# A change to a kernel

A Trainium2 kernel in raw Bass. Each change is traced through the code before it is run; then its result is given, and at the end why.

## The inputs

From the reference program:

~~~python
D_MODEL = 1024
BATCH = 1
SEQ = 512
DEPTH = 2
N_MIXERS = 2
N_GDN_LAYERS = (DEPTH + N_MIXERS - 1) // N_MIXERS
N_MLA_LAYERS = DEPTH // N_MIXERS
GDN_HEADS = 8
GDN_HEAD_DIM = 128
GDN_KEY_DIM = GDN_HEADS * GDN_HEAD_DIM
GDN_VALUE_DIM = GDN_HEADS * GDN_HEAD_DIM
GDN_CONV = 4
GDN_CHUNK = 64
GDN_IN = 2 * GDN_KEY_DIM + 2 * GDN_VALUE_DIM + 2 * GDN_HEADS
MLA_HEADS = 8
MLA_NOPE = 128
MLA_ROPE = 64
MLA_V = 128
MLA_Q_RANK = 384
MLA_KV_RANK = 256
MLA_IN = MLA_Q_RANK + MLA_KV_RANK + MLA_ROPE
ROPE_THETA = 10000.0
Q_BLOCK = 128
D_FF = ((8 * D_MODEL + 3 * 256 - 1) // (3 * 256)) * 256
N_MOD = 6
EPS = 1e-6
CHUNK = 64
MEM_LEN = 256
NEG_INF = -1e30
A_Q_HEADS = 8
A_KV_HEADS = 2
A_HEAD_DIM = 64
A_WINDOW = 128
A_WIN_CHUNKS = A_WINDOW // CHUNK
A_WIDTH = A_Q_HEADS * A_HEAD_DIM
B_HEADS = 4
B_KEY_DIM = 128
B_VAL_DIM = 128
B_WIDTH = B_HEADS * B_VAL_DIM
ROT_BASE = 10000.0
C_WIDTH = D_MODEL
C_CONV = 3
X_HEADS = 4
X_HEAD_DIM = D_MODEL // X_HEADS
ODD_IN = 4 * C_WIDTH
def setup_inputs(seed=0):
    out = dict(first_inputs(seed))
    for name, value in second_inputs(seed + 1).items():
        if name != "x":
            out[name + "_2"] = value
    return out
def setup_inputs(seed=0):
    import zlib
    import numpy as np
    out = dict(_drawn_inputs(seed))
    spreads = {}
    factors = {'gdn_norm_g': 3.212,
     'mla_q_norm_g': 8.0,
     'mla_kv_norm_g': 6.393,
     'e_norm_2': 5.453,
     'e_sink_2': 64.0,
     'o_norm_2': 17.451,
     'o_conv_b_2': 64.0,
     'c_norm_2': 8.0,
     'c_mem_norm_2': 8.0,
     'final_norm_2': 29.912}
    for name, (base, spread) in spreads.items():
        noise = np.random.default_rng([zlib.crc32(name.encode()), seed]).standard_normal(out[name].shape)
        drawn = base * np.exp(spread * noise) if base else spread * noise
        out[name] = __import__('jax').numpy.asarray(drawn.astype(out[name].dtype))
    for name, factor in factors.items():
        out[name] = (out[name] * factor).astype(out[name].dtype)
    return out
~~~

## The kernel

This version passes the check below. Parts that the changes do not touch are left out, as marked.

~~~python
from contextlib import ExitStack, contextmanager
import numpy as np
import concourse.bass as bass
from concourse import mybir
ALU = mybir.AluOpType
ACT = mybir.ActivationFunctionType
AX_X = mybir.AxisListType.X
F32 = mybir.dt.float32
F32R = mybir.dt.float32r
I32 = mybir.dt.int32
P = 128
T = 512
TT = T // P
D = 1024
KD = D // P
# ... lines 16 to 22 left out
LN_EXP = "natural_log_exp_and_others"
CHUNK = 64
HALF = 64
TABLES = ["ident", "ones", "upto", "decay_neg", "strict", "causal_neg", "band_neg0", "band_neg1"]
HALF_TABLES = ["ident64"] + [f"level{n}" for n in range(6)]
def tables():
    i = np.arange(P)
    row, col = i[:, None], i[None, :]
# ... lines 31 to 40 left out
    row, col = i[:, None] % HALF, i[None, 0:HALF]
# ... lines 42 to 46 left out
    square = np.concatenate([np.asarray(t[name], np.float32) for name in TABLES + HALF_TABLES], 1)
# ... lines 48 to 60 left out
    cols = np.stack([np.tile(inv_rope, 4),
                     np.tile(np.repeat(np.array([1.0, -1.0], f), 32), 2)], 1).astype(f)
# ... lines 63 to 73 left out
SLAB0, USE0 = {}, {}
_s = _u = 0
for _name, _n in PLAN:
    SLAB0[_name], USE0[_name] = _s, _u
# ... lines 78 to 81 left out
SUM0 = [0] + [6 * r for r in range(9)]
SS0 = [0] + [KD + 2 * r for r in range(9)]
# ... lines 84 to 89 left out
ADA_ROWS = 2
ADA_HEAD = 8
ADA_ORDER = (0, 4, 1, 5, 2, 6, 3, 7)
ADA_LAYER = 6 * D // (ADA_ROWS * P)
# ... lines 94 to 104 left out
    def settle(self, n=None):
        self.eng.wait_ge(self.sem, self.off + self.base + (self.n if n is None else n))
# ... lines 107 to 116 left out
def build(nc, a, out):
    ctx = ExitStack()
    with ctx:
        def sb(name, shape, dt=F32):
            return ctx.enter_context(nc.sbuf_tensor(name, shape, dt))
        def sem(name):
            return ctx.enter_context(nc.semaphore(name))
        xT = sb("xT", [P, KD, T])
# ... lines 125 to 128 left out
        RA = sb("RA", [P, 24, T], F32R)
        yH, yL = RA[:, 0:8], RA[:, 8:16]
# ... lines 131 to 133 left out
        WIDE = sb("WIDE", [P, 8, T])
        adaw = [WIDE[:, 4 * n:4 * n + 4].rearrange("p (r a) t -> p r (a t)", r=ADA_ROWS) for n in range(2)]
        cbc = sb("cbc", [P, D])
        A = sb("A", [P, 18, T])
# ... lines 138 to 140 left out
        sq = sb("sq", [P, 2, T])
# ... lines 142 to 145 left out
        tab = sb("tab", [P, len(TABLES) * P + len(HALF_TABLES) * HALF])
        def table(name):
            if name in HALF_TABLES:
                at = len(TABLES) * P + HALF_TABLES.index(name) * HALF
                return tab[:, at:at + HALF]
            n = TABLES.index(name)
            return tab[:, n * P:(n + 1) * P]
        ident, ones = table("ident"), table("ones")
        vec = sb("vec", [P, 2 * P])
        at, col = 0, {}
# ... lines 156 to 165 left out
        cols2 = sb("cols2", [P, 2])
        bc8 = sb("bc8", [P, 3, 8])
        cw = sb("cw", [P, 24, 4])
# ... lines 169 to 172 left out
        S = sb("S", [P, 2, P])
        mx, nm, esum, rinv = sb("mx", [P, 2]), sb("nm", [P, 2]), sb("esum", [P, 2]), sb("rinv", [P, 2])
        mss = sb("mss", [P, 4])
        emx, enm, esk, ers = (sb(n, [P, 2, 2]) for n in ("emx", "enm", "esk", "ers"))
        chunk_decay = sb("chunk_decay", [P, 8])
        pick = sb("pick", [P, 8], F32R)
        gate_row = RA[0:64, 14:16]
# ... lines 180 to 182 left out
        acc = [ctx.enter_context(nc.psum_tensor(f"bank{n}", [P, T], F32)) for n in range(2)]
        mid = ctx.enter_context(nc.psum_tensor("mid", [P, 5, T], F32))
        B7 = ctx.enter_context(nc.psum_tensor("bank7", [P, T], F32))
        SS, B3, B4, B6, B5 = (mid[:, n] for n in range(5))
# ... lines 187 to 193 stand in the diff
        def square_at(k, squares, bank, banked):
            return bank if banked and 0 < k < KD - 1 else squares[:, 0 if k else 1, :]
        cqH, cqL, ckH, ckL = RA[:, 16:19], RA[:, 19:22], RA[:, 22:24], RA[:, 6:8]
        rope_cos, rope_sin, kr = A[:, 16], A[:, 17], A[:, 5]
        qn, qr, kn = (A[:, 0:2], WIDE[:, 2:4]), (A[:, 2], WIDE[:, 4]), (A[:, 3:5], WIDE[:, 5:7])
# ... lines 199 to 204 stand in the diff
        e_q, e_g, e_k, e_v = (A[:, 6], A[:, 0]), (A[:, 7], A[:, 1]), (A[:, 4], A[:, 5]), A[:, 2]
        r_q, r_g, r_k, r_v, r_tok = (A[:, 3], WIDE[:, 0]), (A[:, 15], WIDE[:, 1]), A[:, 12], A[:, 13], A[:, 14]
        r_masked = (cbc[:, 0:T], cbc[:, T:2 * T])
# ... lines 208 to 214 left out
        w_split = sem("w_split")
        slab_done = sem("slab_done")
        taken = [sem(f"taken{n}") for n in range(2)]
        ada_loaded = [sem(f"ada_loaded{n}") for n in range(3)]
        ada_summed, c_in = sem("ada_summed"), sem("c_in")
        tab_in = sem("tab_in")
        small_in, x_in, vec_in, par_in, wide_in, mem_in = (
            sem(n) for n in ("small_in", "x_in", "vec_in", "par_in", "wide_in", "mem_in"))
        turned, turned_out = sem("turned"), sem("turned_out")
        act_own, dve_own, pool_own = sem("act_own"), sem("dve_own"), sem("pool_own")
        x_ready, sq_ready, ss_done = sem("x_ready"), sem("sq_ready"), sem("ss_done")
        sq_summed = sem("sq_summed")
        fsq_ready, fsq_summed, fss_done, fvar_ready = (sem(n) for n in ("fsq_ready", "fsq_summed", "fss_done", "fvar_ready"))
        late_ready, pre_silu, post_silu = sem("late_ready"), sem("pre_silu"), sem("post_silu")
        rstd_ready, t_ready, hh_ready, h_ready = sem("rstd_ready"), sem("t_ready"), sem("hh_ready"), sem("h_ready")
        yt_ready, yh_ready, y_ready = sem("yt_ready"), sem("yh_ready"), sem("y_ready")
# ... lines 231 to 233 left out
        sil_ready, u_ready, vec_ready, f_norm = sem("sil_ready"), sem("u_ready"), sem("vec_ready"), sem("f_norm")
        l_sc, l_nm, l_exp, l_pn, l_tr, l_pt, l_pv = (
            sem(n) for n in ("l_sc", "l_nm", "l_exp", "l_pn", "l_tr", "l_pt", "l_pv"))
# ... lines 237 to 240 left out
        x_memt, x_memp, x_memhi, x_vp, x_vtok, x_pv = (sem(f"x_{n}") for n in ("memt", "memp", "memhi", "vp", "vtok", "pv"))
        kv_out, kv_in, kv_copied = sem("kv_out"), sem("kv_in"), sem("kv_copied")
        out_done, scaled_out = sem("out_done"), [sem(f"scaled_out{t}") for t in range(TT)]
        otok = A[:, 8:16].rearrange("p (t a) c -> p t (a c)", t=TT)
# ... lines 245 to 251 left out
        def slab_view(t, kc, cols=P):
# ... lines 253 to 259 left out
        def by_cols(w, cols=P):
            return w.rearrange("(k p) (n c) -> n p k c", p=P, c=cols)
        @block.sync
        def _(sp):
# ... lines 264 to 267 left out
            def load_ada(n):
                slot = ada_use(n)[0]
                if n >= 3:
                    sp.wait_ge(ada_summed, n - 2 if n < ADA_HEAD else n - 1)
                of = ADA_ORDER[n] if n < ADA_HEAD else n
                rows = a["ada_t"][of // ADA_LAYER].rearrange("(n r p) k -> n p r k", p=P, r=ADA_ROWS)
                sp.dma_start(adaw[slot], rows[of % ADA_LAYER]).then_inc(ada_loaded[slot], 16)
            vkv0 = by_cols(a["c_wkv_2"][0])
            def load_kv(n):
                s = SLAB0["m0"] + n if n < 8 else SLAB0[f"kv{n // 2 - 4}"] + n % 2
                i, j = divmod(n, 4)
                load(s, vkv0[2 * i + j + 8 if j < 2 else 2 * i + j - 2], KD)
# ... lines 280 to 291 left out
            def ffn_loads(f):
                gate, up = by_cols(a["ffn_w_gate"][f]), by_cols(a["ffn_w_up"][f])
                for part, (k0, n) in enumerate(PARTS):
                    s0 = SLAB0[f"f{f}{part}up"]
                    for i in range(n):
# ... lines 297 to 300 left out
                        if f == 0:
                            for group in range(ADA_EDGE[k0 + i], ADA_EDGE[k0 + i + 1]):
                                load_ada(group)
                    residual_loads(f"f{f}{part}down", a["ffn_w_down"][f][k0 * P:(k0 + n) * P, :], n)
# ... lines 305 to 343 stand in the diff
            for n in range(8, 12):
                load_kv(n)
            head_ada(7)
            residual_loads("gdn_out", a["gdn_w_out"][0], KD)
# ... lines 348 to 386 left out
            for r in range(2):
# ... lines 388 to 409 left out
                if r == 0:
                    v = by_cols(a["o_w_in_2"][0])
                    for i in range(0, 8):
                        for j in range(4):
# ... lines 414 to 420 stand in the diff
        @block.gpsimd
        def _(pool):
            def split(s, n):
                raw, high, low = stage[s % 2], wH[s % WSLOTS], wL[s % WSLOTS]
                pool.wait_ge(w_loaded[s % 2], (s // 2 + 1) * 16)
                if s >= WSLOTS:
                    pool.wait_ge(slab_done, s - WSLOTS + 1)
                pool.tensor_scalar(high[:, 0:n], raw[:, 0:n], 1.0, 0.0, ALU.mult, ALU.add).then_inc(w_high, 1)
# ... lines 429 to 447 left out
        def _(pe):
# ... lines 449 to 452 left out
            def halves(s, kc=KD, cols=P):
                return slab_view(wH[s % WSLOTS], kc, cols), slab_view(wL[s % WSLOTS], kc, cols)
# ... lines 455 to 462 left out
            def slab(s, slot, uses, xh, xl, kc=KD, n=T):
                pe.wait_ge(w_split, s + 1)
                free(slot, uses)
                product(acc[slot], s, xh, xl, kc, n).then_inc(slab_done, 1)
# ... lines 467 to 497 left out
            def final_squares():
# ... lines 499 to 501 left out
                pe.matmul(B7[:], ones, tb[:, 0, :], start=False, stop=True).then_inc(fss_done, 1)
            def summed_squares(r):
                pe.wait_ge(sq_summed, SUM0[r] + 6)
                pe.matmul(SS[:], ones, sq[:, 1, :], start=True, stop=False).then_inc(ss_done, 1)
                pe.wait_ge(sq_ready, KD * r + KD)
                pe.matmul(SS[:], ones, sq[:, 0, :], start=False, stop=True).then_inc(ss_done, 1)
            def out_turn(k):
                pe.wait_ge(f_norm, k + 1)
# ... lines 510 to 522 stand in the diff
                    for j in range(2):
                        if first and j == 0:
                            pe.wait_ge(w_split, s0 + 1)
                            free(0, u0 // 2)
                            for k in range(kc):
                                pe.wait_ge(ready, count - kc + k + 1)
# ... lines 529 to 541 left out
                    summed_squares(r)
            def memory(r, n):
# ... lines 544 to 551 stand in the diff
                        mm = pe.transpose(mem_banks[r][n][:, k * MEM + t * P:k * MEM + (t + 1) * P],
                                          mtok[:, t, f * P:(f + 1) * P], ident)
                mm.then_inc(x_memp, 1)
            def ffn(f, r):
                for part, (k0, n) in enumerate(PARTS):
                    name = f"f{f}{part}up"
                    s0, u0 = SLAB0[name], USE0[name]
# ... lines 559 to 567 left out
            pe.transpose(B3[:, 0:P], A[:, 16, 0:P], ident)
# ... lines 569 to 576 stand in the diff
                    slab(SLAB0[name] + j, j % 2, USE0[name] // 2 + j // 2, memH, memL, n=MEM)
            def x_turn(ks):
                for k in ks:
                    if k >= 2:
                        pe.wait_ge(x_ready, k - 1)
                    turn_over(x_banks[k % 2], [xtok[:, t, k * P:(k + 1) * P] for t in range(TT)]).then_inc(turned, 1)
            def norm_squares(ks):
# ... lines 584 to 600 stand in the diff
                pe.wait_ge(h_ready, k + 1)
                both = RA[:, 0, 32 * k:32 * k + P]
                pe.matmul(B3[:], both, hH[:, k, :], start=k == 0, stop=False)
                mm = pe.matmul(B3[:], both, hL[:, k, :], start=False, stop=k == KD - 1)
# ... lines 605 to 639 left out
            def out_step(name, n, k, ready):
                s, u = SLAB0[name], USE0[name] // 2
                if n == 0:
                    pe.wait_ge(w_split, s + 2)
                    free(0, u)
                    free(1, u)
                pe.wait_ge(y_ready, ready)
                for j in range(2):
                    h, l = (w[:, k, :] for w in halves(s + j))
                    pe.matmul(acc[j][:], h, yH[:, k, :], start=n == 0, stop=False)
                    pe.matmul(acc[j][:], h, yL[:, k, :], start=False, stop=False)
# ... lines 651 to 672 stand in the diff
                            at = b ^ (t % 2 & take)
# ... lines 674 to 734 left out
                for t in range(TT):
# ... lines 736 to 746 left out
                    if t < TT - 1:
                        pe.matmul(B5[:, c], kdec[:, c], vn[:, c], start=True, stop=True).then_inc(g["s_ps"], 1)
                    mm = pe.matmul(B6[:, c], vn[:, c], attn[:, c], start=t == 0, stop=True)
                mm.then_inc(g["o_ps"], 1)
# ... lines 751 to 760 stand in the diff
            gate_sums()
# ... lines 762 to 764 left out
            for i in range(0, 7):
# ... lines 766 to 771 stand in the diff
                if n > 2:
                    pe.wait_ge(kv_copied, 2 * n - 4)
                for j in range(2):
                    s = SLAB0[f"kv{n}"] + j
                    pe.wait_ge(w_split, s + 1)
                    product((B3, B7)[j], s, memH, memL, n=MEM).then_inc(slab_done, 1)
# ... lines 778 to 784 left out
            def latent(i, steps):
                s = SLAB0["mla"] + i * 3
                for c in steps:
                    item, k = divmod(c, 3) if c < 9 else (3 + (c - 9) // 2, (c - 9) % 2)
                    b, uses = latent_use(i, item)
# ... lines 790 to 879 left out
                latent_pair(i)
# ... lines 881 to 889 stand in the diff
            def attend(base, units, score, widths, pv, fill=None):
                for u in range(units + 2):
                    if u < units:
                        pe.wait_ge(exp_done, base + u + 1)
                        score(u, (B3, B4)[u % 2]).then_inc(sc_ready, 1)
# ... lines 895 to 969 left out
            def e_window(i):
                cuts = (4, 4, 4) if i < 3 else (3, 3, 2)
                j, at = i - 1, 0
                def fill(n):
                    pair_chunks(SLAB0[f"e_w{i}"], USE0[f"e_w{i}"] // 2, range(at, at + n))
                    return at + n
                for t in range(TT):
# ... lines 977 to 1001 left out
                    elif t == 3:
# ... lines 1003 to 1030 stand in the diff
                pe.wait_ge(x_memt, r * 8 + 8)
                qx, vx = A[:, 0:2], A[:, 3].rearrange("p (a b) -> p a b", a=2)
# ... lines 1033 to 1038 left out
                def turn(i, ahead):
                    n = 2 if r == 0 else 6
                    s0, u0 = SLAB0[f"x{r}"] + i * n, USE0[f"x{r}"] // 2 + i * n // 2
# ... lines 1042 to 1063 left out
                    def pv(u):
                        if u < TT - 2:
                            return
                        cols = slice(0, (TT - 1) * P) if u == TT - 2 else slice((TT - 1) * P, T)
# ... lines 1068 to 1077 left out
                    def fill(w):
                        if ahead:
                            pair_chunks(s1, u1, range(edge[w], edge[w + 1]))
                        if r == 0 and w == 0:
                            pe.wait_ge(y_ready, 24 + 2 * i)
                            values_turn()
                        if not ahead:
                            for k in ((0, 1), (2,), (3, 4), (5,))[w]:
                                out_step(f"x{r}_out", k, k, 24 + 16 * r + k + 1)
# ... lines 1087 to 1091 left out
                first_pair(f"x{r}", SLAB0[f"x{r}"] + 2 * r, USE0[f"x{r}"] // 2 + r, lambda: summed_squares(RUN_OF[f"x{r}"]))
                if r:
                    memory_slabs(SLAB0["x1"] + 4, USE0["x1"] // 2 + 2, range(2))
# ... lines 1095 to 1103 stand in the diff
                slab(SLAB0["o"] + j, j % 2, USE0["o"] // 2 + 1, hH, hL)
            for i in range(1, 8):
                for j in range(4):
# ... lines 1107 to 1118 stand in the diff
            act.sem_inc(exp_done, 2)
            act.sem_inc(pt_ready, 2)
            def inv_sqrt(ready, count, out, in_, mean, times=1.0, load=True):
                if load:
                    act.preload_act_table_set(LN_EXP)
                act.wait_ge(ready, count)
                own(act.activation(out, in_, ACT.Ln, scale=mean, bias=EPS))
                own.settle()
                return act.activation(out, out, ACT.Exp, scale=-0.5, bias=float(np.log(times)))
            def rstd_of(r, out=rstd[:]):
                inv_sqrt(ss_done, SS0[r + 1], out, SS[:], 1.0 / D).then_inc(rstd_ready, 1)
            def norm(which, shift, load=True, kv=None):
# ... lines 1131 to 1133 left out
                for i in range(0, KD // 2):
# ... lines 1135 to 1138 left out
                    if kv is not None and i < 2:
                        kv_copies(kv, (i,))
            def residual(name, r, gain=None, final=None, out=False):
# ... lines 1142 to 1155 stand in the diff
                    act.activation(square_at(k, sq, B3, final is not None), xT[:, k, :], ACT.Square).then_inc(sq_ready, 1)
                    if final is not None:
# ... lines 1158 to 1163 stand in the diff
                act.wait_ge(turned, 9 + k + 1)
                act.activation(otok[:, :, k * P:(k + 1) * P], (B4, B5)[k % 2][:].rearrange("p (t c) -> p t c", c=P),
                               ACT.Copy).then_inc(turned_out, 1)
# ... lines 1167 to 1192 left out
            def memory_high(r, n):
                act.wait_ge(x_memp, r * 4 + n + 1)
                for k in range(2):
                    f = 2 * n + k
                    act.activation(memH[:, f], mem_banks[r][n][:, k * MEM:(k + 1) * MEM], ACT.Copy,
                                   scale=col[f"cm{r}"][:, f:f + 1]).then_inc(x_memhi, 1)
            def ffn(f, r):
                for part, (k0, n) in enumerate(PARTS):
                    s0, u0 = SLAB0[f"f{f}{part}up"], USE0[f"f{f}{part}up"] // 2
                    for i in range(n):
                        copy_sum(0, s0 + i * 2, A[:, 0], ACT.Silu)
                        act.wait_ge(taken[1], u0 + i + 2)
                        act.activation(uH[:, i, :], A[:, 1], ACT.Copy).then_inc(sil_ready, 1)
                        if f == 0 and part == 2 and i == 4:
                            act.wait_ge(m["ang"], 2)
# ... lines 1208 to 1226 stand in the diff
                for j in js:
                    copy_sum(j % 2, SLAB0["m0"] + j, early_kv[:, j], n=MEM)
            def early_spill(half):
                for b in range(2):
# ... lines 1231 to 1240 stand in the diff
                    if k >= 2:
                        act.wait_ge(ss_done, k - 1)
                    act.activation(sq[:, k % 2, :], xT[:, k, :], ACT.Square).then_inc(sq_ready, 1)
            def kv_copies(n, js=range(2)):
                for j in js:
# ... lines 1246 to 1248 left out
                    else:
                        act.wait_ge(slab_done, SLAB0[f"kv{n}"] + j + 1)
                        act.activation(to, (B3, B7)[j][:, 0:MEM], ACT.Copy).then_inc(kv_copied, 1)
            def first_high(ks):
                for k in ks:
# ... lines 1254 to 1275 stand in the diff
                row, b, of = (k_, q, vraw)[j], j % 2, (1, 0, 2)[j]
                act.wait_ge(slab_done, SLAB0["gdn"] + i * 4 + j + 1)
                if i:
                    act.wait_ge(*((g["ktr"], i), (g["qd"], i), (g["vtr"], i))[j])
                act.activation(row, acc[b][:], ACT.Copy, scale=cw[:, of * 8 + i, 3:4]).then_inc(g["row"], 1)
# ... lines 1281 to 1544 left out
            def cross(r):
# ... lines 1546 to 1549 left out
                def turn(i):
# ... lines 1551 to 1554 left out
                    for c in range(2):
                        act.wait_ge(x_pv, r * 8 + i * 2 + c + 1)
                        high_y(0, i * 2 + c, (SS, B7)[c][:])
# ... lines 1558 to 1563 stand in the diff
            YT_SKIP[0] = 16
            memory_load()
            memory_rows(1)
            for i in range(0, 8):
# ... lines 1568 to 1570 left out
                act.activation(A[:, 2], A[:, 2], ACT.Silu).then_inc(post_silu, 1)
                high_y(32 + i, i)
                if 3 <= i < 7:
# ... lines 1574 to 1583 stand in the diff
        def _(dve):
            own = Own(dve, dve_own)
            for b in range(2):
                dve.sem_inc(taken[b], 1)
# ... lines 1588 to 1593 left out
            def ada_sum(n, rows=range(ADA_ROWS)):
                slot, uses = ada_use(n)
# ... lines 1596 to 1628 left out
            def residual(name, gate, r=None, gain=None, norm=None, final=False):
                s0, u0 = SLAB0[name], USE0[name]
                def add_square(k):
                    if r is not None and 1 <= k < KD - 1:
                        dve.wait_ge(sq_ready, KD * r + k + 1)
                        if k >= 2:
                            dve.wait_ge(sq_summed, SUM0[r] + k - 1)
                        dve.tensor_tensor(sq[:, 1, :], sq[:, 1, :], square_at(k, sq, B3, final), ALU.add).then_inc(sq_summed, 1)
                def add_final(k):
                    if final and 1 <= k < KD - 1:
                        dve.wait_ge(fsq_ready, k + 1)
                        if k >= 2:
# ... lines 1641 to 1649 stand in the diff
                        dve.wait_ge(hh_ready, KD * NORM_OF[norm] + k + 1)
                        if final:
                            dve.tensor_tensor(hL[:, k, :], (B5, B6)[k % 2], hH[:, k, :].bitcast(F32), ALU.subtract).then_inc(h_ready, 1)
# ... lines 1653 to 1694 left out
            def ffn(f):
                for part, (k0, n) in enumerate(PARTS):
                    s0, u0 = SLAB0[f"f{f}{part}up"], USE0[f"f{f}{part}up"] // 2
# ... lines 1698 to 1717 left out
            own(dve.memset(zeros8[:], 0.0))
# ... lines 1719 to 1729 stand in the diff
                dve.wait_ge(ada_summed, 2 * pair + 2)
                own(dve.scalar_tensor_tensor(out=gainA[:, 0, cols], in0=modT[:, 8 + 2 * pair:10 + 2 * pair], scalar=1.0,
                                             in1=col["mix0"][:, cols], op0=ALU.add, op1=ALU.mult))
# ... lines 1733 to 1738 left out
                for k in ks:
                    dve.wait_ge(hh_ready, k + 1)
                    dve.scalar_tensor_tensor(out=hL[:, k, :], in0=(B4, B7)[k % 2][:], scalar=modT[:, k:k + 1],
# ... lines 1742 to 1750 stand in the diff
                first_norm(pair)
            for pair in range(2, 4):
# ... lines 1753 to 1758 stand in the diff
            gs, attn = (gs0, gs1), dec
            gl = chunk_decay
            def halves(t):
                return t.rearrange("p (t c) -> p t c", c=HALF)
# ... lines 1763 to 1809 left out
                dve.tensor_tensor(halves(XTs), on_tiles(table("ident64"), HALF), halves(XTs), ALU.subtract).then_inc(g["xt"], 1)
# ... lines 1811 to 2192 left out
            for i in range(0, 8):
# ... lines 2194 to 2214 left out
                low_y(32 + i, i)
                if 3 <= i < 7:
# ... lines 2217 to 2222 stand in the diff
                dve.tensor_scalar(otok[:, t], otok[:, t], mss[:, t:t + 1], None, ALU.mult).then_inc(scaled_out[t], 1)
def pieces_of(x, bits=8, n=4):
    out = []
    for _ in range(n):
        scale = 2.0 ** (bits - 1 - np.floor(np.log2(x)))
# ... lines 2228 to 2261 left out
    square, wide, cols = tables()
# ... lines 2263 to 2271 left out
~~~

## The check

Each version is built for the chip and then run in the instruction-level simulator with its race detector on. The run must end, and the outputs must be finite and agree with the reference within bounds. A version can fail by a data race, a semaphore race, a deadlock, NaN or inf, wrong values, a read of memory that it has not written, or a refusal by the build. The simulator fills memory that was never written with NaN and refuses most reads of bytes that still belong to an earlier tile.

## Change 1, to the kernel above

~~~diff
--- before.py
+++ after.py
@@ -187,7 +187,7 @@
         B34, B56 = mid[:, 1:3], mid[:, 3:5]
         rstd, tn = B6, (B4, B5)
         c_bank, x_banks = mid[:, 3:5].rearrange("p a c -> p (a c)"), (B3, B4)
-        mem_banks = ((B3, B7, B4, SS), (B3, B7, B3, B7))
+        mem_banks = ((B7, SS, B3, B4), (B3, B7, B3, B7))
         kv_tile = tuple(tb[:, n % 2] for n in range(4))
         x0_k, x0_v = (A[:, 2], A[:, 7], A[:, 10], A[:, 11]), (A[:, 4], A[:, 12], A[:, 13], A[:, 14])
         late, late2 = A[:, 17], A[:, 16]
@@ -199,6 +199,13 @@
         vt = tuple(v.rearrange("p a (b c) -> p (a b) c", c=2 * P) for v in (A[:, 6:8], WIDE[:, 0:2]))
         l_prob = (A[:, 8:10], A[:, 10:12])
         l_pT = tuple(v.rearrange("p a c -> p (a c)") for v in (A[:, 12:14], A[:, 14:16]))
+        out_bank = {"gdn_out": SS, "mla_out": B3, "e_out": B3, "x0_out": B3, "o_out": B3, "x1_out": B3}
+        def out_use(name, k):
+            if name not in out_bank or k < 2:
+                return acc[k % 2], k % 2, k // 2
+            if k == 2:
+                return out_bank[name], 1, 1
+            return (acc[1], 1, k // 2) if k % 2 == 0 else (acc[0], 0, k // 2)
         def latent_use(i, item):
             n = 7 * i + item
             return n % 2, USE0["mla"] // 2 + n // 2
@@ -305,39 +312,46 @@
             sp.dma_start(tab[:, 0:2 * P], a["square"][:, 0:2 * P]).then_inc(small_in, 16)
             sp.dma_start(A[:, 16, 0:P], a["vectors"][0:P, :]).then_inc(vec_in, 16)
             sp.dma_start(A[0:VEC_ROWS - P, 17, 0:P], a["vectors"][P:VEC_ROWS, :]).then_inc(vec_in, 16)
+            sp.dma_start(A[:, 0:8].rearrange("p (t a) c -> p t (a c)", t=TT),
+                         a["x"][0].rearrange("(t p) d -> p t d", p=P)).then_inc(x_in, 16)
             sp.dma_start(A[:, 8:12].rearrange("p (t a) c -> p t (a c)", t=2),
                          a["mem_2"][0].rearrange("(t p) d -> p t d", p=P)).then_inc(mem_in, 16)
             for j in range(2):
                 load_kv(j)
+            load_ada(0)
             win = a["gdn_w_in"][0]
             for j in range(2):
                 sp.dma_start(ab_raw[:, 4 * j:4 * j + 4],
                              win[512 * j:512 * (j + 1), 4 * D:4 * D + 16].rearrange("(k p) c -> p k c", p=P)).then_inc(g["ab_in"], 16)
-            sp.dma_start(tab[:, 2 * P:], a["square"][:, 2 * P:]).then_inc(tab_in, 16)
-            sp.dma_start(cols2[:], a["cols"]).then_inc(tab_in, 16)
+            load_kv(2)
+            load_ada(1)
+            load_kv(3)
+            sp.wait_ge(m["mem"], 1)
+            load_ada(2)
+            load_kv(4)
+            load_ada(3)
+            load_kv(5)
+            load_ada(4)
+            load_kv(6)
+            load_ada(5)
+            load_kv(7)
+            load_ada(6)
+            sp.dma_start(cw[:], a["gdn_conv_w"][0].rearrange("(n p) c -> p n c", p=P)).then_inc(par_in, 16)
             sp.dma_start(bc8[:, 0, :], a["gdn_a_log"].broadcast_to((P, 8))).then_inc(par_in, 16)
             sp.dma_start(bc8[:, 1, :], a["gdn_dt_bias"].broadcast_to((P, 8))).then_inc(par_in, 16)
             sp.dma_start(bc8[:, 2, :], a["e_sink_2"].broadcast_to((P, 8))).then_inc(par_in, 16)
-            sp.dma_start(cw[:], a["gdn_conv_w"][0].rearrange("(n p) c -> p n c", p=P)).then_inc(par_in, 16)
-            load_kv(2)
-            load_kv(3)
-            load_ada(3)
-            load_kv(4)
-            load_ada(4)
-            load_kv(5)
-            load_ada(5)
-            load_kv(6)
-            load_ada(6)
-            load_kv(7)
-            load_ada(7)
             vin = by_cols(win[:, 0:4 * D])
-            def head_slabs(i):
-                for j in range(4):
+            def head_slabs(i, js=range(4)):
+                for j in js:
                     load(SLAB0["gdn"] + i * 4 + j, vin[i + 8 * (1, 0, 2, 3)[j]], KD)
             def head_ada(i):
                 for n in range(ADA_HEAD + (3 * i + 1) // 2, ADA_HEAD + (3 * i + 4) // 2):
                     load_ada(n)
-            head_slabs(0)
+            head_slabs(0, range(2))
+            load_ada(7)
+            sp.dma_start(tab[:, 2 * P:], a["square"][:, 2 * P:]).then_inc(tab_in, 16)
+            sp.dma_start(cols2[:], a["cols"]).then_inc(tab_in, 16)
+            head_slabs(0, range(2, 4))
             for i in range(0, 7):
                 head_slabs(i + 1)
                 head_ada(i)
@@ -414,7 +428,7 @@
                             load(SLAB0["o"] + i * 4 + j, v[i + 8 * j], KD)
                     residual_loads("o_out", a["o_w_out_2"][0], KD)
             rows = out[0].rearrange("(t p) d -> t p d", p=P)
-            for t in range(TT):
+            for t in (2, 0, 3, 1):
                 sp.wait_ge(scaled_out[t], 1)
                 sp.dma_start(rows[t], otok[:, t]).then_inc(out_done, 16)
             sp.wait_ge(out_done, 16 * TT)
@@ -510,13 +524,18 @@
                 if k >= 2:
                     pe.wait_ge(turned_out, k - 1)
                 turn_over((B4, B5)[k % 2], [A[:, k, t * P:(t + 1) * P] for t in range(TT)]).then_inc(turned, 1)
-            def out_squares():
-                pe.wait_ge(sq_summed, SUM0[8] + 6)
-                pe.wait_ge(sq_ready, KD * 8 + KD)
+            def out_squares(j):
+                if j:
+                    pe.wait_ge(sq_summed, SUM0[8] + 6)
+                else:
+                    pe.wait_ge(sq_ready, KD * 8 + KD)
                 for t in range(TT):
-                    for j in (1, 0):
-                        mm = pe.matmul(SS[:, t:t + 1], sq[:, j, t * P:(t + 1) * P], ones[:, 0:1], start=j == 1, stop=j == 0)
-                mm.then_inc(ss_done, 2)
+                    mm = pe.matmul((SS, B7)[j][:, t:t + 1], sq[:, j, t * P:(t + 1) * P], ones[:, 0:1], start=True, stop=True)
+                mm.then_inc(ss_done, 1)
+            def behind_x1(k):
+                if k == KD - 2:
+                    out_squares(1)
+                out_turn(k)
             def residual(name, xh, xl, kc, ready, count, r=None, behind=None):
                 s0, u0 = SLAB0[name], USE0[name]
                 def turn(i, first=False):
@@ -544,8 +563,11 @@
                 mtok = A[:, 8:12].rearrange("p (t a) c -> p t (a c)", t=2)
                 if n == 0:
                     pe.wait_ge(m["mem"], r + 1)
-                if r and n >= 2:
-                    pe.wait_ge(x_memt, r * 8 + 2 * n - 2)
+                if n >= 2:
+                    if r:
+                        pe.wait_ge(x_memt, r * 8 + 2 * n - 2)
+                    else:
+                        pe.wait_ge(x_ready, KD)
                 for k in range(2):
                     for t in range(2):
                         f = 2 * n + k
@@ -569,8 +591,10 @@
             rows = VEC_ROWS - P
             pe.transpose(B3[:, P:VEC_ROWS], A[0:rows, 17, 0:P], ident[0:rows, 0:rows]).then_inc(turned, 1)
             pe.wait_ge(vec_ready, 1)
-            for n in range(4):
-                memory(0, n)
+            pe.wait_ge(c_in, 17)
+            for n in range(2):
+                mm = pe.matmul(c_bank[:, n * T:(n + 1) * T], ones[0:1, :], cbc[0:1, n * T:(n + 1) * T], start=True, stop=True)
+            mm.then_inc(m["c"], 1)
             xtok = A[:, 0:8].rearrange("p (t a) c -> p t (a c)", t=TT)
             def kv_slabs(name, js):
                 for j in js:
@@ -584,17 +608,16 @@
                 for k in ks:
                     pe.wait_ge(sq_ready, k + 1)
                     pe.matmul(SS[:], ones, sq[:, k % 2, :], start=k == 0, stop=k == KD - 1).then_inc(ss_done, 1)
+            pe.wait_ge(x_in, 16)
+            x_turn(range(KD))
+            for n in range(4):
+                memory(0, n)
             pe.wait_ge(x_memt, 8)
             kv_slabs("m0", (0,))
-            pe.wait_ge(x_in, 16)
-            x_turn(range(4))
+            norm_squares(range(4))
             kv_slabs("m0", (1,))
-            x_turn(range(4, KD))
-            kv_slabs("m0", (2,))
-            norm_squares(range(4))
-            kv_slabs("m0", (3,))
             norm_squares(range(4, KD))
-            kv_slabs("m0", range(4, 8))
+            kv_slabs("m0", range(2, 8))
             pe.wait_ge(pool_own, 1)
             pe.wait_ge(g["ab_lo"], 1)
             for k in range(KD):
@@ -651,22 +674,35 @@
                     mm = pe.matmul(acc[j][:], l, yH[:, k, :], start=False, stop=n == KD - 1)
                     if n == KD - 1:
                         mm.then_inc(slab_done, 1)
+            def out_third(name, n, k, ready):
+                s, bank = SLAB0[name] + 2, out_bank[name]
+                if n == 0:
+                    pe.wait_ge(w_split, s + 1)
+                pe.wait_ge(y_ready, ready)
+                h, l = (w[:, k, :] for w in halves(s))
+                pe.matmul(bank, h, yH[:, k, :], start=n == 0, stop=False)
+                pe.matmul(bank, h, yL[:, k, :], start=False, stop=False)
+                mm = pe.matmul(bank, l, yH[:, k, :], start=False, stop=n == KD - 1)
+                if n == KD - 1:
+                    mm.then_inc(slab_done, 1)
             def out_rest(name, behind=None):
-                for i in range(1, KD // 2):
-                    for j in range(2):
-                        slab(SLAB0[name] + i * 2 + j, j, USE0[name] // 2 + i, yH, yL)
-                        if behind:
-                            if i * 2 + j == 2:
-                                behind(0)
-                            behind(i * 2 + j - 1)
+                for n in range(3, KD):
+                    _, b, uses = out_use(name, n)
+                    slab(SLAB0[name] + n, b, USE0[name] // 2 + uses, yH, yL)
+                    if behind:
+                        for k in {3: (0, 1), 4: (2, 3)}.get(n, (n - 1,)):
+                            behind(k)
             def head(i, ahead):
-                def fill(first, end, step=None, kv=None):
+                def fill(first, end, step=None, kv=None, third=()):
                     if ahead:
                         head_sums(i + 1, range(first, end))
                     elif kv is not None:
                         kv_slabs(f"kv{kv // 2}", (kv % 2,))
                     elif step is not None:
                         out_step("gdn_out", step, step, step + 1)
+                    if not ahead:
+                        for k in third:
+                            out_third("gdn_out", k, k, k + 1)
                 def blocks(out, lhs, left, rhs, right, take, put, bs=(0, 1)):
                     for t in range(TT):
                         for b in bs:
@@ -751,10 +787,10 @@
                 if ahead:
                     head_squares(i + 1)
                     head_rows(i + 1)
-                fill(28, 30)
+                fill(28, 30, third=(0, 1))
                 pe.wait_ge(g["osq"], i + 1)
                 pe.matmul(B4[:], ones, osq, start=True, stop=True).then_inc(g["oss"], 1)
-                fill(30, 32, 6)
+                fill(30, 32, 6, third=(2, 3, 4))
             head_sums(0, range(KD, KD + 2))
             gates_of_tokens()
             head_sums(0, range(KD + 2, 2 * KD + 3))
@@ -766,6 +802,8 @@
                 head(i, True)
             head(7, False)
             out_step("gdn_out", 7, 7, 8)
+            for k in range(5, KD):
+                out_third("gdn_out", k, k, k + 1)
             out_rest("gdn_out")
             summed_squares(1)
             def kv_beside(n):
@@ -881,9 +919,15 @@
             out_step("mla_out", 4, 4, 8 + 5)
             latent_turn(4 * TT - 1)
             out_step("mla_out", 5, 5, 8 + 6)
+            pe.wait_ge(l_exp, 4 * TT)
+            for k in (0, 1):
+                out_third("mla_out", k, k, 8 + k + 1)
             latent_values(4 * TT - 1)
+            out_third("mla_out", 2, 2, 8 + 3)
             for k in (6, 7):
                 out_step("mla_out", k, k, 8 + k + 1)
+            for k in range(3, KD):
+                out_third("mla_out", k, k, 8 + k + 1)
             out_rest("mla_out")
             summed_squares(3)
             ffn(1, 4)
@@ -1003,28 +1047,32 @@
                         ret_turn(i)
             for i in range(0, 4):
                 e_window(i)
-            def e_out(n):
+            def e_out(n, step=out_step):
                 k = E_ORDER[n]
-                out_step("e_out", n, k, 16 + 2 * (k % 4) + k // 4 + 1)
+                step("e_out", n, k, 16 + 2 * (k % 4) + k // 4 + 1)
             window_turn(E_UNITS - 1)
+            e_out(0)
             ret_scores(3, 0)
-            e_out(0)
             window_values(E_UNITS - 1)
+            e_out(1)
             ret_scores(3, 1)
-            e_out(1)
             ret_values(3, 0)
+            e_out(2)
             ret_scores(3, 2)
-            e_out(2)
             ret_values(3, 1)
+            e_out(3)
             ret_scores(3, 3)
-            e_out(3)
             ret_values(3, 2)
             e_out(4)
             ret_values(3, 3)
             e_out(5)
             ret_squares(3)
             e_out(6)
+            for n in range(4):
+                e_out(n, out_third)
             e_out(7)
+            for n in range(4, KD):
+                e_out(n, out_third)
             out_rest("e_out")
             def cross(r):
                 base = UNIT0[f"x{r}"]
@@ -1095,9 +1143,13 @@
                 for i in range(0, 3):
                     turn(i, True)
                 turn(3, False)
+                for k in range(2):
+                    out_third(f"x{r}_out", k, k, 24 + 16 * r + k + 1)
                 for k in (6, 7):
                     out_step(f"x{r}_out", k, k, 24 + 16 * r + k + 1)
-                out_rest(f"x{r}_out", out_turn if r else None)
+                for k in range(2, KD):
+                    out_third(f"x{r}_out", k, k, 24 + 16 * r + k + 1)
+                out_rest(f"x{r}_out", behind_x1 if r else None)
             cross(0)
             first_pair("o", SLAB0["o"], USE0["o"] // 2, lambda: summed_squares(RUN_OF["o"]))
             for j in range(2, 4):
@@ -1107,12 +1159,18 @@
                     slab(SLAB0["o"] + i * 4 + j, j % 2, USE0["o"] // 2 + i * 2 + j // 2, hH, hL)
                 if 3 <= i < 7:
                     memory(1, i - 3)
-            for k in range(KD):
+            for k in range(KD - 1):
                 out_step("o_out", k, k, 32 + k + 1)
+            pe.wait_ge(x_memt, 16)
+            for k in range(2):
+                out_third("o_out", k, k, 32 + k + 1)
+            out_step("o_out", KD - 1, KD - 1, 32 + KD)
+            for k in range(2, KD):
+                out_third("o_out", k, k, 32 + k + 1)
             out_rest("o_out")
             cross(1)
+            out_squares(0)
             out_turn(KD - 1)
-            out_squares()
         @block.scalar
         def _(act):
             own = Own(act, act_own)
@@ -1142,14 +1200,15 @@
                 u0 = USE0[name] // 2
                 act.wait_ge(ss_done, SS0[r])
                 for k in range(KD):
-                    act.wait_ge(taken[k % 2], u0 + k // 2 + 2)
+                    _, b, uses = out_use(name, k)
+                    act.wait_ge(taken[b], u0 + uses + 2)
                     if gain is not None:
                         if final is not None:
                             if k >= 2:
                                 act.wait_ge(h_ready, KD * NORM_OF["e"] + k - 1)
                             act.activation((B5, B6)[k % 2], xT[:, k, :], ACT.Copy, scale=gain[:, k:k + 1])
                         act.activation(hH[:, k, :], xT[:, k, :], ACT.Copy, scale=gain[:, k:k + 1]).then_inc(hh_ready, 1)
-                    if out:
+                    if out and k < KD - 1:
                         act.activation(A[:, k], xT[:, k, :], ACT.Copy, scale=col["final2"][:, k:k + 1]).then_inc(f_norm, 1)
                     if k >= 2:
                         act.wait_ge(sq_summed, SUM0[r] + k - 1)
@@ -1158,6 +1217,8 @@
                         if k >= 2:
                             act.wait_ge(fsq_summed, k - 1)
                         act.activation(square_at(k, tb, B4, True), xT[:, k, :], ACT.Square, scale=final[:, k:k + 1]).then_inc(fsq_ready, 1)
+                    if out and k == KD - 1:
+                        act.activation(A[:, k], xT[:, k, :], ACT.Copy, scale=col["final2"][:, k:k + 1]).then_inc(f_norm, 1)
                     if out and k:
                         out_chunk(k - 1)
             def out_chunk(k):
@@ -1208,19 +1269,11 @@
                             act.activation(rope_sin, A[:, 2], ACT.Sin).then_inc(m["sin"], 1)
                             act.activation(rope_cos, A[:, 3], ACT.Sin, scale=-1.0, bias=float(np.pi / 2)).then_inc(m["sin"], 1)
                 residual(f"f{f}2down", r, *((gain2, col["final"]) if f else ()))
-            act.dma_start(cbc[:], a["c"].broadcast_to((P, D))).then_inc(c_in, 16)
-            act.dma_start(A[:, 0:8].rearrange("p (t a) c -> p t (a c)", t=TT),
-                          a["x"][0].rearrange("(t p) d -> p t d", p=P)).then_inc(x_in, 16)
-            for n in range(2):
-                rows = a["ada_t"][0].rearrange("(n r p) k -> n p r k", p=P, r=ADA_ROWS)
-                act.dma_start(adaw[n], rows[ADA_ORDER[n]]).then_inc(ada_loaded[n], 16)
+            act.dma_start(cbc[0:1, :], a["c"]).then_inc(c_in, 16)
             act.wait_ge(c_in, 16)
-            own(act.activation(cbc[:], cbc[:], ACT.Silu))
-            own.settle()
-            act.activation(c_bank, cbc[:], ACT.Copy).then_inc(m["c"], 1)
+            act.activation(cbc[0:1, :], cbc[0:1, :], ACT.Silu).then_inc(c_in, 1)
             act.preload_act_table_set(LN_EXP)
             memory_rows(0)
-            act.dma_start(adaw[2], rows[ADA_ORDER[2]]).then_inc(ada_loaded[2], 16)
             for n in range(4):
                 memory_high(0, n)
             def early_copies(js):
@@ -1231,10 +1284,6 @@
                     act.wait_ge(taken[b], USE0["m0"] // 2 + 2 * half + 3)
                 act.dma_start(kv_rows[4 * half:4 * half + 4].rearrange("j p t -> p j t"),
                               early_kv[:, 4 * half:4 * half + 4]).then_inc(kv_out, 16)
-            def x_copies(ks):
-                for k in ks:
-                    act.wait_ge(turned, k + 2)
-                    act.activation(xT[:, k, :], x_banks[k % 2], ACT.Copy).then_inc(x_ready, 1)
             def squares_of_x(ks):
                 for k in ks:
                     act.wait_ge(x_ready, k + 1)
@@ -1254,22 +1303,22 @@
                     act.wait_ge(t_ready, k + 1)
                     act.activation(hH[:, k, :], (B4, B7)[k % 2][:], ACT.Identity, bias=modT[:, k:k + 1]).then_inc(hh_ready, 1)
             early_copies((0,))
-            x_copies(range(4))
+            squares_of_x(range(4))
             early_copies((1,))
-            x_copies(range(4, KD))
-            early_copies((2,))
-            squares_of_x(range(4))
-            early_copies((3,))
-            early_spill(0)
             squares_of_x(range(4, KD))
             inv_sqrt(ss_done, SS0[1], SS, SS[:], 1.0 / D, load=False).then_inc(rstd_ready, 1)
-            early_copies((4, 5))
+            act.wait_ge(m["c"], 1)
+            act.activation(cbc[:], c_bank, ACT.Copy).then_inc(c_in, 1)
+            early_copies(range(2, 5))
             first_high(range(2))
+            early_copies((5,))
+            first_high(range(2, 4))
             early_copies((6,))
-            first_high(range(2, 4))
+            first_high(range(4, 6))
             early_copies((7,))
-            early_spill(1)
-            first_high(range(4, KD))
+            first_high(range(6, KD))
+            for half in range(2):
+                early_spill(half)
             q, k_, v, gs0, E, dec, gs1, LT, kdec, XT, ktok, wT, Pm, vn = (A[:, n] for n in range(14))
             gs, attn = (gs0, gs1), dec
             def head_sum(i, j):
@@ -1558,6 +1607,8 @@
                 turn(0)
                 for i in range(1, 4):
                     turn(i)
+                if r:
+                    act.preload_act_table_set(LN_EXP)
                 residual(f"x{r}_out", RUN_OF["out" if r else "o"], None if r else col["o_norm"], out=r == 1)
             cross(0)
             rstd_of(RUN_OF["o"], late)
@@ -1574,10 +1625,9 @@
                     memory_high(1, i - 3)
             residual("o_out", RUN_OF["x1"], col["cn1"])
             cross(1)
-            act.preload_act_table_set(LN_EXP)
-            out_chunk(KD - 1)
-            inv_sqrt(ss_done, SS0[9], mss[:, 0:TT], SS[:, 0:TT], 1.0 / D, load=False).then_inc(rstd_ready, 1)
+            inv_sqrt(sq_summed, SUM0[9] + 1, mss[:, 0:TT], mss[:, 0:TT], 1.0 / D, load=False).then_inc(rstd_ready, 1)
             act.wait_ge(rstd_ready, 9)
+            act.wait_ge(turned_out, KD)
             for t in (0, 1):
                 act.activation(otok[:, t], otok[:, t], ACT.Copy, scale=mss[:, t:t + 1]).then_inc(scaled_out[t], 1)
         @block.vector
@@ -1641,9 +1691,10 @@
                             dve.wait_ge(fsq_summed, k - 1)
                         dve.tensor_tensor(tb[:, 1, :], tb[:, 1, :], square_at(k, tb, B4, True), ALU.add).then_inc(fsq_summed, 1)
                 for k in range(KD):
+                    bank, b, _ = out_use(name, k)
                     dve.wait_ge(slab_done, s0 + k + 1)
-                    dve.scalar_tensor_tensor(out=xT[:, k, :], in0=acc[k % 2][:], scalar=gate[:, k:k + 1], in1=xT[:, k, :],
-                                             op0=ALU.mult, op1=ALU.add).then_inc(taken[k % 2], 1)
+                    dve.scalar_tensor_tensor(out=xT[:, k, :], in0=bank[:], scalar=gate[:, k:k + 1], in1=xT[:, k, :],
+                                             op0=ALU.mult, op1=ALU.add).then_inc(taken[b], 1)
                     if gain is not None:
                         add_square(k - 1)
                         add_final(k - 1)
@@ -1719,11 +1770,14 @@
             own(dve.memset(ones8[:], 1.0))
             dve.wait_ge(turned, 1)
             dve.tensor_copy(vec[:, 0:VEC_ROWS], B3[:, 0:VEC_ROWS]).then_inc(vec_ready, 1)
-            dve.wait_ge(m["c"], 1)
+            for k in range(KD):
+                dve.wait_ge(turned, k + 2)
+                dve.tensor_copy(xT[:, k, :], x_banks[k % 2]).then_inc(x_ready, 1)
             dve.wait_ge(vec_ready, 1)
-            own(dve.memset(gate_row.bitcast(F32), 0.0))
             for n in range(4):
                 memory_low(0, n)
+            own(dve.memset(gate_row.bitcast(F32), 0.0))
+            dve.wait_ge(m["c"], 1)
             def first_norm(pair):
                 ks = range(2 * pair, 2 * pair + 2)
                 cols = slice(2 * pair, 2 * pair + 2)
@@ -1742,9 +1796,6 @@
                                              in1=hH[:, k, :].bitcast(F32), op0=ALU.add, op1=ALU.subtract).then_inc(h_ready, 1)
             for n in range(4):
                 ada_sum(n)
-            dve.wait_ge(tab_in, 32)
-            unit = table("ident64")[0:64]
-            dve.tensor_tensor(pick[0:64, :], unit[:, 0:8], unit[:, 32:40], ALU.add).then_inc(g["pick"], 1)
             dve.wait_ge(x_ready, KD)
             dve.wait_ge(rstd_ready, 1)
             for pair in range(2):
@@ -1753,6 +1804,10 @@
                 for n in range(2 * pair, 2 * pair + 2):
                     ada_sum(n)
                 first_norm(pair)
+            dve.wait_ge(tab_in, 32)
+            unit = table("ident64")[0:64]
+            dve.tensor_tensor(pick[0:64, :], unit[:, 0:8], unit[:, 32:40], ALU.add).then_inc(g["pick"], 1)
+            dve.wait_ge(c_in, 18)
             dve.wait_ge(h_ready, KD)
             pads = A[:, 14:18].rearrange("p a c -> p (a c)")[:, 0:3 * 516].rearrange("p (n c) -> p n c", n=3)
             q, k_, v, gs0, E, dec, gs1, LT, kdec, XT, ktok, wT, Pm, vn = (A[:, n] for n in range(14))
@@ -2217,6 +2272,13 @@
                     memory_low(1, i - 3)
             residual("o_out", ones8, RUN_OF["x1"], col["cn1"], "x1")
             cross(1)
+            dve.wait_ge(ss_done, SS0[9] - 1)
+            own(dve.tensor_copy(mss[:, 0:TT], B7[:, 0:TT]))
+            own.settle()
+            dve.wait_ge(ss_done, SS0[9])
+            dve.tensor_tensor(mss[:, 0:TT], mss[:, 0:TT], SS[:, 0:4], ALU.add).then_inc(sq_summed, 1)
+            dve.wait_ge(turned, 9 + KD)
+            dve.tensor_copy(otok[:, :, (KD - 1) * P:], B5[:].rearrange("p (t c) -> p t c", c=P)).then_inc(turned_out, 1)
             dve.wait_ge(rstd_ready, 9)
             dve.wait_ge(turned_out, KD)
             for t in (2, 3):
~~~

### Trace

1. Hunks in order.
 - `mem_banks[0]` becomes (B7, SS, B3, B4).
 - New `out_bank`/`out_use`: a residual's slab k=2 moves to SS or B3.
 - SP head: x, ada 0..7, kv 0..7, cw, bc8, tab and cols2 are reordered; a wait on `m["mem"]` is added. Output rows go in order 2,0,3,1.
 - PE: `out_squares(j)` into SS or B7; `behind_x1`; `memory` waits; c broadcast by matmul into c_bank (B6, B5); x turned before memory; kv order; `out_third`; `out_rest`; e_out order.
 - ACT: `residual` takes `out_use`; c is loaded as one row; x copies removed; copies, spills and `first_high` reordered; tail changed.
 - DVE: x copies; memset and pick moved; `c_in` 18; tail copies into mss and otok.

2. c path. The DMA brings `c_in` to 16. ACT waits 16, then Silu on `cbc[0:1]` gives 17. PE waits 17 and multiplies `ones[0:1, :]` (K=1, M=128) by 512 columns, once per bank, start and stop both True, into B6 and B5. N=512 fp32 is one bank, and both operands start at partition 0. `m["c"]` then rises to 1. ACT waits for it and copies c_bank to all of cbc, giving 18. Could that copy overwrite the row PE still reads? No: `m["c"]` is on the last matmul, and TensorE completes in order.

3. DVE `ada_sum` 0..7 may read c_bank while ACT copies it. Two reads carry no data race, but the Trainium skill's PSUM page says ACT and DVE reads of one bank in the same cycle also collide on silicon. The body of `ada_sum` is left out, so its source is not shown, and no printed write to those banks overlaps. The question stays a small risk. PE's later users of B5/B6 come behind `h_ready` 8, which follows both the ACT copy and `ada_sum(7)`.

4. x path. vec brings `turned` to 1. x_turn k writes (B3, B4)[k%2], and from k=2 waits `x_ready` k-1. DVE waits `turned` k+2, copies, and increments. k=0: turned 2, x_ready 1. k=2: PE waits 1, so B3 was read. k=7: PE waits 6. B3's first overwrite follows `vec_ready`. ACT squares wait `x_ready` k+1.

5. memory(0, n). n=0 in B7 and n=1 in SS have no earlier printed reader. n=2 in B3 and n=3 in B4 wait `x_ready` 8, so both x banks are drained. norm_squares reuses SS after `x_memt` 8, which means all low parts are done. first_norm's B4/B7 come behind DVE's wait for `rstd_ready` 1, which follows `x_memt` 8 through `ss_done` and ACT. Closed.

6. Circular waits at the head. PE order: m0(0), squares 0..3, m0(1), squares 4..7, m0(2..7). ACT: copy 0, squares 0..3, copy 1, squares 4..7, inv_sqrt, copies 2..4, high 0,1, copy 5, high 2,3, copy 6, high 4,5, copy 7, high 6,7. m0(5) needs only copy 3, m0(6) copy 4, m0(7) copy 5. So copy 5 waits on no first_high that waits on it.

7. SP. `load_ada(3)` waits `ada_summed` 1, from ada 0, already issued; DVE reaches it after x and mem, issued earlier. `load_ada(6)` waits 4: ada 3 was issued before it. first_norm(3) needs ada 7, issued after the first two gdn slabs. Those need stage slots, so splits 6 and 7, which wait for earlier m0 slabs only if WSLOTS (left out) is 7 or less; PE finishes these without high 6,7. `load_ada(7)` waits 5, supplied by `ada_sum(4)`. tab_in 32 is issued before the last two slabs of head 0. No cycle in the printed lines.

8. `adaw[2]` was filled by ACT's queue after memory_rows(0); now SP waits `m["mem"]` 1, the semaphore that frees PE to read the finished rows. Its address is left out. That wait replaces ACT's queue order.

9. Does the gate_row memset, now behind memory_low, wipe memL? memL must survive the heads for the kv0..kv3 products, and gate_row is used in the heads. An overlap would already destroy one of them, so the two are disjoint. Pick still has its own semaphore.

10. `out_use`, taken counts. k=0: (0,0); 1: (1,0); 2: (1,1); 3: (0,1); 4: (1,2); 5: (0,2); 6: (1,3); 7: (0,3). Each semaphore gets four, with index equal to rank in DVE order. ACT waits base 1 + u0 + uses + 1, which is right. Slab 3 in acc[0] waits for k=0, slab 4 in acc[1] for k=2 (hence k=1), slab 7 for k=5. `ffn` names fall to the old mapping.

11. slab_done order. DVE waits s0+k+1. In gdn, mla, e, x and o the last out_step (two increments) precedes the last out_third (third increment). Each third has start at n=0, stop at n=7, and all eight k once: gdn 0,1 / 2,3,4 / 5..7; mla 0,1 / 2 / 3..7; e 0..3 / 4..7; x and o 0,1 / 2..7. All are complete.

12. Third banks. x: B3 held scores. The last pT and pv waits in turn 3 imply that its exp was done, and pv goes to SS/B7. o: memory(1) uses B3, and the added `x_memt` 16 waits for its last reader; DVE reaches it by i=6. mla: the wait on `l_exp` 16 drains the last scores; the increment count and the bank of latent_values are left out. e: the bank of ret_squares is left out; the third starts after e_out(6). gdn: SS inside head 7 is partly unseen. The next summed_squares follows sq_summed +6, so DVE has read k=2 of SS.

13. e order. e_out(n) waits 16+2(k%4)+k//4+1. E_ORDER is left out. If it pairs 0,4,1,5,2,6,3,7, the first four need 17..20, belonging to pairs 0 and 1, issued long before ret_scores(3, ·). Moving them ahead adds no cycle under that order.

14. Tail, PE side. After slab 3: turns 0,1; after 4: turns 2,3; 5: 4; 6: 5; 7: out_squares(1), turn 6. out_squares(1) waits 42+6=48; the sixth add follows slab 6, issued before it. ACT k=7 waits 48 before reusing `sq[:,0]`, squares, writes f_norm 8, then chunk 6 waits `turned` 16, supplied by turn 6. Next come out_squares(0) on sq_ready 72 and turn 7 on f_norm 8, turned_out 6. It writes B5, whose chunk 5 is read. No cycle.

15. Tail counts. SS0[8]=22, SS0[9]=24. out_squares(1) gives 23 and out_squares(0) gives 24. DVE waits 23, copies B7 to mss, settles, waits 24, adds SS (one PSUM input) and raises sq_summed to 49. ACT waits SUM0[9]+1=49. B7 and SS get single start/stop columns, so cleared bits do no harm.

16. turned_out comes from ACT for chunk 6 and DVE for chunk 7, unordered. Could a wait be met by the wrong one? The remaining waits are for all 8, so both are needed. The last waits come before any scaling of otok. `preload_act_table_set` moves ahead of Copy and Square only. Closed.

17. Weighing: no printed access is unordered and no wait lacks its increments. The riskiest new access is `out_third` in B3 for "o_out", closed by `pe.wait_ge(x_memt, 16)`. What is left is hidden bank use in the ret, latent and gdn heads, and the double read of c_bank. The forecast is a pass.

Verdict before the run: it passes the check (chance of passing: 77 in 100).

### Result

The version failed with a data race.

~~~text
PsumBankConflict: PSUM bank conflict (core 0): Activation READ(mid) and the earlier DVE READ(mid) both use PSUM bank 5, partitions 0-31, and nothing orders them: the earlier instruction is DVE instruction #35 and engine Activation is only synchronized with DVE instructions through #19.
Prior Instruction I-16425 : DVE TENSOR_TENSOR_REDUCE out=[dt.float32@WIDE_set+1024:[[4096, 128], [1, 1024]], dt.float32@modT_set+11:[[96, 128], [1, 1]]] in=[dt.float32@WIDE_set+1024:[[4096, 128], [1, 1024]], dt.float32@mid_set+1536:[[2560, 128], [1, 1024]], dt.float32@vec_set+11:[[256, 128], [1, 1]], 1] isa_opcode=174 verify=True op_name=TENSOR_TENSOR_REDUCE rd1_en=True subdim=0 shape=CustomDveShape.TTSS imm2=0.0 row=1 perf_max=0 stateful=False 
Current Instruction I-14572 : ACT Activation wait:S[m_c]>=1 out=[dt.float32@cbc_set:[[1024, 128], [1, 1024]]] in=[dt.float32@mid_set+1536:[[2560, 128], [1, 1024]], 0, 1, 0] func=ActivationFunctionType.Copy  update:S[c_in]++1
~~~

## Trying a fix

Step 3 left this open. `ada_sum` (DVE #35) reads `c_bank`, PSUM banks 5 and 6, behind `m["c"]` alone, and so does the ACT copy into `cbc`. DVE must take `c_in` 18 before `ada_sum(0)`; delaying the copy instead would reopen B5/B6 for PE.

~~~diff
--- before.py
+++ after.py
@@ -1779,4 +1779,5 @@
             own(dve.memset(gate_row.bitcast(F32), 0.0))
             dve.wait_ge(m["c"], 1)
+            dve.wait_ge(c_in, 18)
             def first_norm(pair):
                 ks = range(2 * pair, 2 * pair + 2)
~~~

The third increment of `c_in` is on the ACT copy, so every `ada_sum` now follows it. That copy needs `ss_done` 8, m0 slabs 0 and 1, and the DVE's x copies and `memory_low`, all earlier on DVE; SP issues those slabs before `load_ada(3)` waits for `ada_summed`. No cycle appears. The later wait for 18 becomes redundant. A second fault in the hidden heads or the new third banks remains the main risk. Chance of passing: 77 in 100.

The patched version passed the check.

The run confirms that waiting for the copy orders the two reads; the patched version was not run on a chip. It cures the fault but gives up overlap: `ada_sum(0)` now also waits for the squares and `inv_sqrt` ahead of the copy. The copy could stand right after the Silu, with the new wait on DVE kept; that was not run. "DVE must take" is too strong, and "would reopen B5/B6 for PE" does not hold for a short delay. An ACT wait for `ada_summed` 4 before the copy, also not run, would order the reads as well. `first_high`, and through `hh_ready` the `h_ready` 8 that PE waits for, would still come after the copy.

## Why change 1 failed

The deciding rule, from the Trainium skill's PSUM page, is that two engines on one bank and quadrant at the same time collide, reads included. Before the change ACT wrote `c_bank` and then raised `m["c"]`, on which DVE waited, and no printed ACT line of the head read it afterwards. On a chip, overlap raises `PSUM_COLLISION` and mostly gives the readers wrong data. Whether these two overlap in time there is not run.

The trace in hindsight. Step 3 reached the exact pair and let it go: "Two reads carry no data race", "The question stays a small risk". The check's fault list does not name a PSUM bank conflict, but the result reports it as a data race, and the same step cited the page by which reads against reads collide. It treated a hazard of the chip as a small risk in the check.

Step 3 also leaned on the missing body of `ada_sum`. The printed lines point to its source: `dve.wait_ge(m["c"], 1)` stands before the `ada_sum` calls, and the deleted ACT line wrote `c_bank` and raised `m["c"]`. No printed wait between `squares_of_x` and the copy names `ada_summed`. Ordering the later PE writers of B5 and B6, as step 3 did, does not order the two readers. Its range of `ada_sum` 0..7 is also too wide: 4 to 7 come behind `first_norm(1)`, whose waits on `hh_ready` are met by `first_high`, after the copy in ACT's order. Only 0 to 3 were unordered against the copy.

Step 17 then said "no printed access is unordered", against step 3. The recounted numbers of steps 10, 14 and 15 hold.

To carry over. When a change adds an access to a PSUM bank, find the waits that order it against every access of another engine to the same bank and quadrant, reads against reads included. A wait on the producer alone leaves the two readers free to collide.
